# A change to a kernel

A Trainium2 kernel in Tile. Each change is traced through the code before it is run; then its result is given, and at the end why.

## The inputs

From the reference program:

~~~python
D_MODEL = 1024
BATCH = 1
SEQ = 2048
DEPTH = 1
HY_WIDTH = 512
HY_GROUPS = 8
HY_ORDER = 2
HY_EMB = 33
HY_BANDS = (HY_EMB - 1) // 2
HY_FILT_HIDDEN = 64
HY_FAST_DECAY = 0.3
HY_SLOW_DECAY = 1.5
HY_DECAY_TARGET = 1e-2
HY_MAX_DECAY = math.log(HY_DECAY_TARGET) / HY_FAST_DECAY
HY_MIN_DECAY = math.log(HY_DECAY_TARGET) / HY_SLOW_DECAY
HY_COLS = 3 * HY_WIDTH
RW_WIDTH = 512
RW_HEAD = 64
RW_HEADS = RW_WIDTH // RW_HEAD
RW_LORA_W = 64
RW_LORA_A = 64
RW_LORA_G = 128
RW_GN_EPS = 64e-5
RW_SIZES = [RW_WIDTH, RW_WIDTH, RW_WIDTH, RW_LORA_W, RW_LORA_W, RW_LORA_A, RW_LORA_A, RW_LORA_G]
RW_OFFSETS = [sum(RW_SIZES[:i + 1]) for i in range(len(RW_SIZES) - 1)]
RW_COLS = sum(RW_SIZES)
GATE_COLS = 2 * D_MODEL
IN_COLS = HY_COLS + RW_COLS + GATE_COLS
FFN_HIDDEN = ((8 * D_MODEL + 3 * 256 - 1) // (3 * 256)) * 256
DN_ALPHA = (2.0 * DEPTH) ** 0.25
DN_BETA = (8.0 * DEPTH) ** -0.25
LN_EPS = 1e-5
kernel_name = "hyena_rwkv7_gated_hybrid_encoder_layer"
~~~

The reference program's inputs, by name, type and shape:

~~~text
x: float32 [1, 2048, 1024]
w_in: float32 [1, 1024, 5504]
hy_conv_w: float32 [1, 3, 1536]
hy_conv_b: float32 [1, 1536]
hy_filt_w1: float32 [1, 33, 64]
hy_filt_b1: float32 [1, 64]
hy_filt_w2: float32 [1, 64, 64]
hy_filt_b2: float32 [1, 64]
hy_filt_w3: float32 [1, 64, 64]
hy_filt_b3: float32 [1, 64]
hy_filt_w4: float32 [1, 64, 2048]
hy_sin_freq: float32 [1, 3, 64]
hy_skip: float32 [1, 2, 512]
rw_mu: float32 [1, 1920]
rw_w0: float32 [1, 2, 512]
rw_w2: float32 [1, 2, 64, 512]
rw_a0: float32 [1, 2, 512]
rw_a2: float32 [1, 2, 64, 512]
rw_g2: float32 [1, 128, 512]
rw_k_k: float32 [1, 512]
rw_k_a: float32 [1, 512]
rw_r_k: float32 [1, 8, 64]
rw_gn_w: float32 [1, 512]
rw_gn_b: float32 [1, 512]
w_hy_out: float32 [1, 512, 1024]
w_rw_out: float32 [1, 512, 1024]
w_o: float32 [1, 1024, 1024]
ln1_w: float32 [1, 1024]
ln1_b: float32 [1, 1024]
ffn_w_gate: float32 [1, 1024, 2816]
ffn_w_up: float32 [1, 1024, 2816]
ffn_w_down: float32 [1, 2816, 1024]
ln2_w: float32 [1, 1024]
ln2_b: float32 [1, 1024]
~~~

## The kernel

This version passes the check below. Parts that the changes do not touch are left out, as marked.

~~~python
import math
import numpy as np
import concourse.bass as bass
import concourse.tile as tile
from concourse import mybir
F32 = mybir.dt.float32
F32R = mybir.dt.float32r
AF = mybir.ActivationFunctionType
ALU = mybir.AluOpType
PSUM = bass.MemoryType.PSUM
DRAM = bass.MemoryType.DRAM
P = 128
L = 2048
D = 1024
KT = D // P
NB = L // 512
NIN = 43
HT = 4
HP = 4
CH = 64
NCH = L // CH
# ... lines 22 to 26 left out
PB = 512
def fft_consts():
# ... lines 29 to 32 left out
    F = np.zeros((32, 128, 2, 2, 32))
    G = np.zeros((32, 2, 2, 32, 64))
# ... lines 35 to 49 left out
    F = F.reshape(32, 128, 128).transpose(1, 0, 2)
    G = G.reshape(32, 128, 64).transpose(1, 0, 2)
# ... lines 52 to 72 left out
    def bd(a, b):
        m = np.zeros((128, 128))
        m[:64, :64] = a.reshape(64, 64)
        m[64:, 64:] = b.reshape(64, 64)
        return m
    M = np.stack([bd(sp, gen), bd(sA, iA), bd(sB, iB), bd(gen, gen), bd(iA, iA), bd(iB, iB)], 1)
    return F, G, M
def shape_consts():
    f = np.float32
    F, G, M = fft_consts()
    Fz = np.concatenate([F[:64, 0::2], F[:64, 1::2]], 0)
    out = {"c_F": F, "c_Fz": Fz, "c_G": G, "c_M": M, "c_ident": np.eye(128)}
    p = np.arange(128)
    ind8 = np.zeros((128, HP, 8))
    for hp in range(HP):
# ... lines 88 to 93 stand in the diff
    i = np.arange(64)
    row, col = i[:, None], i[None, :]
    mb = [row < col, row < col]
    mk = [row < col, row > 63 - col]
    rb = [row <= col, 63 - row >= col]
    rk = [row <= col, row >= col]
    even = lambda b, k: np.stack([np.concatenate([k[d], b[d]], 0) for d in range(2)], 1)
    odd = lambda b, k: np.stack([np.concatenate([b[d], k[d]], 0) for d in range(2)], 1)
    out["c_maskA"] = np.stack([even(mb, mk), odd(mb, mk)], 1)
    out["c_maskR"] = np.stack([even(rb, rk), odd(rb, rk)], 1)
    t = np.linspace(0.0, 1.0, L, dtype=f)
    w = (f(2.0 * math.pi) * np.arange(L, dtype=f) / f(L)).astype(f)
# ... lines 106 to 112 left out
    out["c_feats"] = np.concatenate([feats[fwd.reshape(-1)].T, feats[bwd.reshape(-1)].T], 0)
    out["c_tcol"] = -np.concatenate([t[fwd].T, t[bwd].T], 0)
# ... lines 115 to 118 left out
    e0[0, 0] = 1
    out["c_e0"] = e0
    return {k: np.ascontiguousarray(v, dtype=f) for k, v in out.items()}
def lay_out(a):
    g = lambda n: np.asarray(a[n])[0]
    def cols(w, kt, n):
        return w.reshape(kt, P, n, P).transpose(2, 1, 0, 3)
    def vec(v):
        return v.reshape(-1, P).T
# ... lines 128 to 133 stand in the diff
        "x": x,
        "w_in": cols(g("w_in"), KT, NIN),
        "conv_w": g("hy_conv_w").reshape(3, 12, P).transpose(2, 1, 0),
        "conv_b": vec(g("hy_conv_b")),
        "fw1": g("hy_filt_w1"), "fw2": g("hy_filt_w2"), "fw3": g("hy_filt_w3"),
        "fb": np.stack([g("hy_filt_b1"), g("hy_filt_b2"), g("hy_filt_b3")], 1),
        "fsf": g("hy_sin_freq").T,
        "fw4": g("hy_filt_w4").reshape(64, 2, 2, 512),
        "skip": g("hy_skip").reshape(1, 2, 512),
        "mu": vec(g("rw_mu")),
# ... lines 144 to 150 stand in the diff
        "fg": cols(g("ffn_w_gate"), KT, NF), "fu": cols(g("ffn_w_up"), KT, NF),
        "fd": g("ffn_w_down").reshape(NF, P, D),
    }
    o = {k: np.ascontiguousarray(v) for k, v in o.items()}
    o.update(shape_consts())
    return o
class Layer:
    def __init__(self, tc, ins, out, dbg=None):
        self.tc, self.nc, self.i, self.out = tc, tc.nc, ins, out
        self.dbg = dbg or {}
    def split(self, hi, lo, src):
        nc = self.nc
        nc.scalar.copy(hi, src)
        nc.vector.tensor_tensor(out=lo, in0=src, in1=hi.bitcast(F32), op=ALU.subtract)
    def mm3(self, ps, ah, al, bh, bl, start, stop):
        mm = self.nc.tensor.matmul
        mm(ps, ah, bh, start=start, stop=False)
        mm(ps, ah, bl, start=False, stop=False)
        mm(ps, al, bh, start=False, stop=stop)
    def load(self, pool, name, shape=None, q=None):
        src = self.i[name]
        t = pool.tile(list(shape or src.shape), F32, name="k_" + name)
        (q or self.nc.sync).dma_start(t, src)
        return t
    def sin_layer(self, pool, dst, src_ps, b, sf):
# ... lines 176 to 179 left out
        nc.vector.tensor_scalar(out=arg, in0=src_ps, scalar1=b, scalar2=sf, op0=ALU.add, op1=ALU.mult)
        magic = 1.5 * 2.0 ** 23
        nc.vector.tensor_scalar(out=kf, in0=arg, scalar1=1.0 / (2 * math.pi), scalar2=magic, op0=ALU.mult, op1=ALU.add)
        nc.vector.tensor_scalar(out=kf, in0=kf, scalar1=magic, scalar2=None, op0=ALU.subtract)
# ... lines 184 to 186 left out
        for c in (c1, c2, c3):
            nc.vector.scalar_tensor_tensor(out=arg, in0=kf, scalar=-c, in1=arg, op0=ALU.mult, op1=ALU.add)
        nc.vector.tensor_scalar(out=arg, in0=arg, scalar1=3.1415925, scalar2=-3.1415925, op0=ALU.min, op1=ALU.max)
        nc.scalar.activation(dst, arg, AF.Sin)
    def build(self):
        tc, nc = self.tc, self.nc
        with tc.tile_pool(name="dr", bufs=1, space=DRAM) as dr, tc.tile_pool(name="keep", bufs=1) as keep:
            T = lambda n, s: dr.tile(s, F32, name=n)
            self.ident = self.load(keep, "c_ident")
            self.H3d = T("H3d", [P, 32, P])
            self.ud = T("ud", [27, P, L])
            self.gated = T("gated", [16, P, L])
            self.ABd = T("ABd", [2, NCH, P, HP, 256])
            self.Vd = T("Vd", [L, 512])
# ... lines 201 to 211 stand in the diff
                    self.project()
                    self.chain()
                self.hyena()
            self.merge()
            self.ffn()
    def filter_mlp(self, s, ps):
        nc, i = self.nc, self.i
        feats = self.load(s, "c_feats")
        w1 = s.tile([66, P], F32, name="w1")
# ... lines 221 to 224 left out
        for w in (w1, w2, w3):
            nc.vector.memset(w, 0.0)
        nc.sync.dma_start(w1[0:33, 0:64], i["fw1"])
        nc.sync.dma_start(w1[33:66, 64:128], i["fw1"])
# ... lines 229 to 236 left out
        for b in range(4):
# ... lines 238 to 245 left out
            hv = h.rearrange("p (a b) -> p a b", a=8)
# ... lines 247 to 279 left out
    def dense(self, jobs, xs, nxt=None):
        nxt = nxt or self.weights(jobs[0][0])
        for n, (ct, blocks) in enumerate(jobs):
            w = nxt
            if n + 1 < len(jobs):
                nxt = self.weights(jobs[n + 1][0])
            for b in blocks:
                yield from self.block(ct, b, *w, xs)
    def project(self):
        tc, nc, i = self.tc, self.nc, self.i
        ur = (24, 25, 26, 16, 17, 18, 19, 12, 20, 13, 21, 14, 22, 15, 23)
        def weave(main, total, side, work):
            done = 0.0
            at = 0.0
            for t in main:
                done += t
                while side is not None and at * total < done * work:
                    d = next(side, None)
                    if d is None:
                        side = None
# ... lines 300 to 304 left out
        with tc.tile_pool(name="xp2", bufs=1) as xp2, tc.manual_schedule(engines={mybir.EngineType.PE}):
# ... lines 306 to 316 left out
            with tc.tile_pool(name="mlp", bufs=1) as s, tc.tile_pool(name="mlpp", bufs=2, space=PSUM) as ps:
# ... lines 318 to 320 left out
            with tc.tile_pool(name="prep", bufs=1) as sp, tc.tile_pool(name="prepp", bufs=1, space=PSUM) as pp:
                self.prep_consts(sp)
                weave(self.dense([(ct, (2, 3)) for ct in ur], xs), 155.0, self.prep(sp, pp, 0), 64.0)
                def rest():
                    for b in (1, 2, 3):
                        yield from self.prep(sp, pp, b)
                cts = [*range(12), *range(27, NIN)]
                weave(self.dense([(ct, (2, 3)) for ct in cts], xs), 285.0, rest(), 192.0)
        self.x1 = xs[1]
    def prep_consts(self, s):
        nc = self.nc
        self.mu = self.load(s, "mu")
        self.om = s.tile([P, 15], F32, name="om")
        self.hm = s.tile([P, 15], F32, name="hm")
        nc.vector.tensor_scalar(out=self.om, in0=self.mu, scalar1=-1.0, scalar2=1.0, op0=ALU.mult, op1=ALU.add)
        nc.vector.tensor_scalar(out=self.hm, in0=self.mu, scalar1=0.5, scalar2=None, op0=ALU.mult)
        self.w0 = self.load(s, "w0")
        self.a0 = self.load(s, "a0")
        for t in (self.w0, self.a0):
            nc.vector.tensor_scalar(out=t, in0=t, scalar1=0.5, scalar2=None, op0=ALU.mult)
        self.w2 = self.load(s, "w2")
        self.a2 = self.load(s, "a2")
        self.k_k = self.load(s, "k_k")
        ka = self.load(s, "k_a")
        self.ka_h = s.tile([P, HP], F32, name="ka_h")
        self.ka_1 = s.tile([P, HP], F32, name="ka_1")
        nc.vector.tensor_scalar(out=self.ka_h, in0=ka, scalar1=0.5, scalar2=None, op0=ALU.mult)
        nc.vector.tensor_scalar(out=self.ka_1, in0=ka, scalar1=-0.5, scalar2=1.0, op0=ALU.mult, op1=ALU.add)
# ... lines 349 to 356 stand in the diff
        nc = self.nc
        u = s.tile([P, PB + 2], F32, name="u", tag="u", bufs=2)
        lo, hi = (1 if b == 0 else 0), (PB + 1 if b == L // PB - 1 else PB + 2)
        if b == 0:
            nc.vector.memset(u[:, 0:1], 0.0)
        if b == L // PB - 1:
            nc.vector.memset(u[:, PB + 1:PB + 2], 0.0)
        nc.sync.dma_start(u[:, lo:hi], self.ud[ct, :, PB * b - 1 + lo:PB * b - 1 + hi])
        o = s.tile([P, PB], F32, name=tag, tag=tag, bufs=bufs)
        c = ct - 12
        t = s.tile([P, PB], F32, name="sh", tag="sh", bufs=1)
        nc.vector.tensor_tensor(out=t, in0=u[:, 0:PB], in1=u[:, 2:PB + 2], op=ALU.add)
        nc.scalar.activation(o, u[:, 1:PB + 1], AF.Copy, scale=self.om[:, c:c + 1])
        nc.vector.scalar_tensor_tensor(out=o, in0=t, scalar=self.hm[:, c:c + 1], in1=o, op0=ALU.mult, op1=ALU.add)
        return o
    def prep(self, s, ps, b):
        nc = self.nc
        NC = PB // CH
        tt, ts, stt, act, mm = (nc.vector.tensor_tensor, nc.vector.tensor_scalar, nc.vector.scalar_tensor_tensor,
                                nc.scalar.activation, nc.tensor.matmul)
        def pt():
            return ps.tile([P, PB], F32, name="pp", tag="pp", bufs=3)
        ks = []
        for hp in range(HP):
            ks.append(self.shifted(s, 16 + hp, b, f"k{hp}"))
        yield 4.5
        ssq = ps.tile([8, PB], F32, name="ssq", tag="ssq", bufs=1)
        for hp in range(HP):
            sq = s.tile([P, PB], F32, name="sq", tag="t1", bufs=1)
            act(sq, ks[hp], AF.Square, scale=self.k_k[:, hp:hp + 1])
            if hp == 1:
                yield 0.5
            mm(ssq, self.ind8[:, hp], sq, start=hp == 0, stop=hp == HP - 1)
        rn = s.tile([8, PB], F32, name="rn", tag="rn")
        act(rn, ssq, AF.Sqrt)
        ts(out=rn, in0=rn, scalar1=1e-12, scalar2=None, op0=ALU.max)
        nc.vector.reciprocal(out=rn, in_=rn)
        wd = self.shifted(s, 24, b, "wd")
        act(wd, wd, AF.Tanh)
        ad = self.shifted(s, 25, b, "ad")
        gd = self.shifted(s, 26, b, "gd")
        act(gd, gd, AF.Tanh, scale=0.5)
        ts(out=gd, in0=gd, scalar1=0.5, scalar2=0.5, op0=ALU.mult, op1=ALU.add)
# ... lines 400 to 412 stand in the diff
            nb = pt()
# ... lines 414 to 424 stand in the diff
            nc.scalar.copy(vt[:, :, :, hp], vp[:, 0:PB].rearrange("p (a b v) -> p a b v", b=2, v=64))
            if hp == HP - 1:
                nc.sync.dma_start(self.Vd[PB * b:PB * b + PB].rearrange("(a p) c -> p a c", p=P),
                                  vt.rearrange("p a b h v -> p a (b h v)"))
            ksum = s.tile([P, PB], F32, name="ksum", tag="ksum", bufs=2)
            for d in range(2):
                rows = slice(64 * d, 64 * d + 64)
                dp = pt()
                mm(dp, self.w2[rows, P * hp:P * hp + P], wd[rows], start=True, stop=True)
                ap = pt()
                mm(ap, self.a2[rows, P * hp:P * hp + P], ad[rows], start=True, stop=True)
                sg = s.tile([P, PB], F32, name="sg", tag="sg", bufs=1)
                act(sg, dp, AF.Tanh, bias=self.w0[:, 4 * d + hp:4 * d + hp + 1], scale=0.5)
                act(sg, sg, AF.Copy, scale=0.5, bias=0.5)
                ta = s.tile([P, PB], F32, name="ta", tag="ta", bufs=1)
                act(ta, ap, AF.Tanh, bias=self.a0[:, 4 * d + hp:4 * d + hp + 1], scale=0.5)
                cs = s.tile([P, PB], F32, name="cs", tag="cs", bufs=1)
                nc.vector.tensor_tensor_scan(out=cs, data0=self.smask, data1=sg, initial=0.0, op0=ALU.mult, op1=ALU.add)
                pc = s.tile([P, NC, 65], F32, name="pc", tag="pc", bufs=1)
                cv = cs.rearrange("p (c t) -> p c t", t=CH)
                if d == 0:
                    nc.vector.memset(pc[:, :, 0:1], 0.0)
                    nc.scalar.copy(pc[:, :, 1:65], cv)
# ... lines 448 to 454 left out
                pi = s.tile([P, NC, 64], F32, name="pi", tag="pi", bufs=1)
                act(pi, pc[:, :, o:o + 64], AF.Exp, scale=CDEC)
                e = 64 if d == 0 else 0
                nc.vector.tensor_copy(self.Dk[:, d, hp, NC * b:NC * b + NC], pe[:, :, e])
                AB = s.tile([P, NC, 4, 64], F32, name="AB", tag="AB", bufs=2)
                ch = lambda t: t.rearrange("p (c t) -> p c t", t=CH)
                back = (lambda v: v) if d == 0 else (lambda v: v[:, :, ::-1])
                tt(out=back(AB[:, :, 0]), in0=ch(kk), in1=pe[:, :, d:d + 64], op=ALU.mult)
                tt(out=AB[:, :, 1], in0=ch(r), in1=pe[:, :, o:o + 64], op=ALU.mult)
                tb = s.tile([P, PB], F32, name="tb", tag="tb", bufs=1)
                stt(out=tb, in0=ta, scalar=1.0, in1=kk, op0=ALU.add, op1=ALU.mult)
                kd = ksum if d == 0 else s.tile([P, PB], F32, name="kd", tag="sg", bufs=1)
                act(kd, ta, AF.Identity, scale=self.ka_h[:, hp:hp + 1], bias=self.ka_1[:, hp:hp + 1])
                tt(out=kd, in0=k, in1=kd, op=ALU.mult)
                stt(out=back(AB[:, :, 2]), in0=ch(tb), scalar=-0.5, in1=pi, op0=ALU.mult, op1=ALU.mult)
                tt(out=AB[:, :, 3], in0=ch(kd), in1=pi, op=ALU.mult)
                if d == 1:
                    tt(out=ksum, in0=ksum, in1=kd, op=ALU.add)
                dst = self.ABd[d, NC * b:NC * b + NC, :, hp].rearrange("c p t -> p c t")
                nc.sync.dma_start(dst[64:128], AB[64:128].rearrange("p c a t -> p c (a t)"))
                nc.sync.dma_start(dst[0:64, :, 0:128], AB[0:64, :, 0:2].rearrange("p c a t -> p c (a t)"))
                nc.sync.dma_start(dst[0:64, :, 128:192], AB[0:64, :, 3])
# ... lines 477 to 483 stand in the diff
        tc, nc, i = self.tc, self.nc, self.i
        mm, tt, ts = nc.tensor.matmul, nc.vector.tensor_tensor, nc.vector.tensor_scalar
        NG = 8
# ... lines 487 to 497 stand in the diff
            Xs = []
            for k in range(2):
                X = s.tile([P, 32, 64], F32, name=f"X{k}")
                nc.gpsimd.memset(X[32:64, :, 0:32], 0.0)
                nc.gpsimd.memset(X[96:128, :, 0:32], 0.0)
                Xs.append(X)
            row = [slice(0, 64), slice(64, 128)]
            opp = [slice(64, 128), slice(0, 64)]
            quads = [(64 * (1 - j) + 32 * k, j, k) for j in range(2) for k in range(2)]
            up = [slice(64, 96), slice(0, 32)]
            dn = [slice(96, 128), slice(32, 64)]
            hv = lambda a: a.rearrange("p (h v) -> p h v", h=HP)
            def place(n):
                d, m = divmod(n, NCH)
                return d, (m if d == 0 else NCH - 1 - m)
            def pg(name, shape):
                return ps.tile(list(shape), F32, name=name, tag="pg", bufs=2)
            grp = {}
            def masked(out, p, m):
                tt(out=out, in0=p, in1=m.unsqueeze(1).broadcast_to([P, HP, 64]), op=ALU.mult)
            def begin(g):
                grp[g] = dict(G=s.tile([P, 2, 32, 64], F32, name="G1", tag="G1", bufs=2), Gr=[None] * NG)
            def gram(g, st):
                d, c = place(g * NG + st)
                AB = s.tile([P, HP, 256], F32, name="ABp", tag="ABp", bufs=2)
                nc.sync.dma_start(AB, self.ABd[d, c])
                Gr = s.tile([P, 2, HP, 64], F32, name="Gr", tag="Gr", bufs=14)
                p = [pg("pG", (P, HP, P)), pg("pG", (P, HP, P))]
                for hp in range(HP):
                    for j in range(2):
                        mm(p[j][:, hp], AB[row[j], hp, 128:256], AB[row[j], hp, 0:128], start=True, stop=True)
                        yield 0.217
                for j in range(2):
                    masked(grp[g]["G"][:, j, HP * st:HP * st + HP], p[j][:, :, 0:64], mA[:, j, d])
                    masked(Gr[:, j], p[j][:, :, 64:128], mR[:, j, d])
                grp[g]["Gr"][st] = Gr
            def invert(g):
                G, X = grp[g]["G"], Xs[g % 2]
                N = s.tile([P, 32, 32], F32, name="N", tag="N", bufs=1)
                W = s.tile([P, 32, 32], F32, name="W", tag="W", bufs=1)
                nc.gpsimd.memset(W, 0.0)
                nc.gpsimd.memset(W.rearrange("p a b -> p (a b)")[:, 0:1024:33], 1.0)
                for r0, j, k in quads:
                    q = slice(r0, r0 + 32)
                    nc.vector.transpose(N[q].rearrange("p s t -> p t s"),
                                        G[q, j, :, 32 * k:32 * k + 32].rearrange("p n t -> p t n"))
                for m in range(31):
                    a, b = m + 1, 31 - m
                    tmp = s.tile([P, 272], F32, name="tmp", tag="tmp", bufs=1)
                    tv = tmp[:, 0:a * b].rearrange("p (a b) -> p a b", a=a)
                    tt(out=tv, in0=W[:, 0:a, m:m + 1].broadcast_to([P, a, b]),
                       in1=N[:, m:m + 1, m + 1:32].broadcast_to([P, a, b]), op=ALU.mult)
                    tt(out=W[:, 0:a, m + 1:32], in0=W[:, 0:a, m + 1:32], in1=tv, op=ALU.add)
                XT = s.tile([P, 32, 32], F32, name="XT", tag="N", bufs=1)
                for r0, j, k in quads:
                    q = slice(r0, r0 + 32)
                    nc.vector.transpose(X[q, :, 32 * k:32 * k + 32].rearrange("p n j -> p j n"),
                                        W[q].rearrange("p i j -> p j i"))
# ... lines 556 to 584 stand in the diff
                AB = s.tile([P, HP, 256], F32, name="AB", tag="AB", bufs=3)
                nc.sync.dma_start(AB, self.ABd[d, c])
                SV = s.tile([P, 2, HP, 64], F32, name="SV", tag="SV", bufs=3)
                for j in range(2):
                    nc.sync.dma_start(SV[row[j], j], hv(self.Vd[64 * c:64 * c + 64, 256 * j:256 * j + 256]))
                ins[n] = AB, SV
            def token_major(n):
                p = pg("pT", (P, HP, P))
                for hp in range(HP):
                    nc.tensor.transpose(p[:, hp], ins[n][0][:, hp, 128:256], self.ident)
                    yield 0.11
                T2s[n] = s.tile([P, HP, P], F32, name="T2", tag="T2", bufs=2)
                nc.scalar.copy(T2s[n], p)
            def step(n):
                d, c = place(n)
                g, st = divmod(n, NG)
                G, Gr, X = grp[g]["G"], grp[g]["Gr"][st], Xs[g % 2]
                if n % NCH == 0:
# ... lines 603 to 605 left out
                AB, SV = ins.pop(n)
# ... lines 607 to 620 left out
                nc.scalar.copy(SV[opp[0], 0], p[opp[0]])
                nc.vector.tensor_copy(SV[opp[1], 1], p[opp[1]])
                yield 0.22
                pd = ps.tile([P, HP, 64], F32, name="pD", tag="pD", bufs=1)
                for hp in range(HP):
                    for j in range(2):
                        mm(pd[row[j], hp], T2[:, hp, row[j]], SV[:, j, hp], start=True, stop=True)
                S1 = s.tile([P, HP, 64], F32, name="S", tag="S", bufs=2)
                tt(out=S1, in0=pd, in1=S, op=ALU.add)
                tt(out=S1, in0=S1, in1=self.Dk[:, d, :, c:c + 1].broadcast_to([P, HP, 64]), op=ALU.mult)
                state[0] = S1
                yield 0.22
                Y = ps.tile([P, HP, 64], F32, name="pY", tag="pY", bufs=1)
                for hp in range(HP):
                    for j in range(2):
                        o = Y[row[j], hp]
                        mm(o, AB[row[j], hp, 64:128], S[row[j], hp], start=True, stop=False)
                        mm(o, Gr[:, j, hp], SV[:, j, hp], start=False, stop=True)
                    if hp == 1:
                        yield 0.1
                if d == 0:
                    ye = s.tile([P, HP, 64], F32, name="ye", tag="ye", bufs=2)
# ... lines 643 to 784 stand in the diff
        with tc.tile_pool(name="hy", bufs=1) as s, tc.tile_pool(name="hyp", bufs=2, space=PSUM) as ps:
            cw = self.load(s, "conv_w")
            cb = self.load(s, "conv_b")
            tcol = self.load(s, "c_tcol")
            e0 = self.load(s, "c_e0")
            def short(ct, o):
                for b in range(NB):
                    u = s.tile([P, 514], F32, name="cu", tag="cu", bufs=2)
                    lo, hi = (1 if b == 0 else 0), (513 if b == NB - 1 else 514)
# ... lines 794 to 797 left out
                    nc.sync.dma_start(u[:, lo:hi], self.ud[ct, :, 512 * b - 1 + lo:512 * b - 1 + hi])
                    ob = o[:, 512 * b:512 * b + 512]
                    nc.scalar.activation(ob, u[:, 1:513], AF.Identity, scale=cw[:, ct, 1:2], bias=cb[:, ct:ct + 1])
                    for j in (0, 2):
                        stt(out=ob, in0=u[:, j:j + 512], scalar=cw[:, ct, j:j + 1], in1=ob, op0=ALU.mult, op1=ALU.add)
# ... lines 803 to 814 left out
            def row(name):
# ... lines 816 to 825 left out
            def turn(U):
                V = s.tile([P, 32, P], F32, name="V", tag="post", bufs=3)
                for q in range(4):
                    sl = slice(32 * q, 32 * q + 32)
# ... lines 830 to 848 left out
                    p = ps.tile([P, 4, P], F32, name="pg", tag="pf")
# ... lines 850 to 868 left out
            def fwd(z):
                U = pre("Uz")
                Uv = U.rearrange("p (q b) c -> p b q c", b=2)
                for q in range(4):
                    for par in range(2):
                        rw = slice(64 * par, 64 * par + 64)
# ... lines 875 to 884 left out
            def product(Vf, Vz):
                Q = pre("Q")
                AB = {}
# ... lines 888 to 895 left out
                def load(q):
                    p = step3(Vf, q)
                    H = s.tile([P, 4, P], F32, name="H", tag="H", bufs=2)
                    nc.scalar.copy(H, p)
                    Hs = s.tile([P, 4, P], F32, name="Hs", tag="Hs", bufs=2)
                    for blk in range(4):
                        a, b = 32 * blk, 32 * (blk ^ 1)
                        nc.sync.dma_start(Hs[b:b + 32], H[a:a + 32])
                    return H, Hs
# ... lines 905 to 928 left out
            with tc.manual_schedule(engines={mybir.EngineType.PE}):
# ... lines 930 to 934 left out
                for c in range(HT):
                    for o in range(2):
                        if o == 0:
                            fill = chainof(turned(x1o, x1), filt(c, 1))
                        elif c + 1 < HT:
                            zn = zt("z")
                            vo = short(c + 1, row("co"))
                            fill = chainof(turned(vo, zn), filt(c + 1, 0))
                        else:
                            fill = iter(())
# ... lines 945 to 961 left out
                                p = ps.tile([P, 8, 64], F32, name="py", tag="po")
# ... lines 963 to 974 left out
    def merge(self):
        tc, nc, i = self.tc, self.nc, self.i
        stt = nc.vector.scalar_tensor_tensor
        with tc.tile_pool(name="mg", bufs=1) as s, tc.tile_pool(name="mgp", bufs=2, space=PSUM) as ps:
            ys = {}
            for n, src in (("h", self.yhd), ("r", self.yrd)):
                for b in range(NB):
                    raw = s.tile([P, 4, 512], F32, name="yraw", tag="yraw", bufs=2)
                    nc.sync.dma_start(raw, src[:, :, 512 * b:512 * b + 512].rearrange("c p t -> p c t"))
                    hi = s.tile([P, 4, 512], F32R, name=f"y{n}h{b}")
                    lo = s.tile([P, 4, 512], F32R, name=f"y{n}l{b}")
                    self.split(hi, lo, raw)
                    ys[n, b] = hi, lo
            for dt in range(8):
                w = {}
                for n, src in (("h", "w_hy"), ("r", "w_rw")):
                    raw = s.tile([P, 4, P], F32, name="wr", tag="wr", bufs=3)
                    nc.sync.dma_start(raw, i[src][dt])
                    hi = s.tile([P, 4, P], F32R, name="wmh", tag="wmh" + n, bufs=2)
                    lo = s.tile([P, 4, P], F32R, name="wml", tag="wml" + n, bufs=2)
# ... lines 995 to 1010 left out
        with tc.tile_pool(name="wo", bufs=1) as s, tc.tile_pool(name="wop", bufs=3, space=PSUM) as ps:
# ... lines 1012 to 1018 left out
            for b in range(NB):
# ... lines 1020 to 1026 left out
                for t in range(4):
                    tk = 4 * b + t
                    tl = slice(P * t, P * t + P)
# ... lines 1030 to 1045 left out
    def norm(self, s, z):
        nc = self.nc
        st = s.tile([P, 2, 6], F32, name="bst", tag="bst", bufs=2)
# ... lines 1049 to 1058 left out
    def ffn(self):
        tc, nc, i = self.tc, self.nc, self.i
        with tc.tile_pool(name="ff", bufs=1) as s, tc.tile_pool(name="ffp", bufs=2, space=PSUM) as ps:
            self.ln_consts(s, "ln2")
            for half in range(2):
                acc = []
                xs = []
                for b in range(2):
                    xh = s.tile([P, KT, 512], F32R, name="fxh", tag=f"fxh{b}")
                    xl = s.tile([P, KT, 512], F32R, name="fxl", tag=f"fxl{b}")
                    for t in range(4):
# ... lines 1070 to 1075 left out
                        for q in range(2):
# ... lines 1077 to 1080 left out
                            hi, lo = (v[:, 4 * q:4 * q + 4, P * t:P * t + P] for v in (xh, xl))
# ... lines 1082 to 1084 left out
                pend = None
                def down(hs):
                    for t in range(8):
                        p = ps.tile([P, 2, 512], F32, name="pd", tag="pd")
                        tl = slice(P * t, P * t + P)
# ... lines 1090 to 1094 left out
                for f in range(NF):
                    w = {}
                    for n in ("fg", "fu", "fd"):
                        raw = s.tile([P, D], F32, name="raw", tag="raw", bufs=3)
                        nc.sync.dma_start(raw, i[n][f].rearrange("p k c -> p (k c)") if n != "fd" else i[n][f])
                        hi = s.tile([P, D], F32R, name="fwh", tag="fwh" + n, bufs=2)
                        lo = s.tile([P, D], F32R, name="fwl", tag="fwl" + n, bufs=2)
# ... lines 1102 to 1105 left out
                    for b in range(2):
                        xh, xl = xs[b]
                        pgt = ps.tile([P, 512], F32, name="pg", tag="pg")
# ... lines 1109 to 1117 left out
                        sl = slice(512 * b, 512 * b + 512)
# ... lines 1119 to 1121 left out
                    pend = hh, hl, w["fd"][0], w["fd"][1]
# ... lines 1123 to 1140 left out
~~~

## The check

Each version is built for the chip and then run in the instruction-level simulator with its race detector on. The run must end, and the outputs must be finite and agree with the reference within bounds. A version can fail by a data race, a semaphore race, a deadlock, NaN or inf, wrong values, a read of memory that it has not written, or a refusal by the build. The simulator fills memory that was never written with NaN and refuses most reads of bytes that still belong to an earlier tile. Tile gives a tile its slot at its first write; tiles of one tag take their slots in the order in which the code first writes them, while other ready work may be reordered; a deadlock over slots is found when the kernel is built. The race detector takes semaphore waits and drains, with what follows from them, as order. Queue order serves between TensorE's matmuls and transposes, except in the row-tile case below; on another engine it does not order a compute instruction's write after an earlier compute instruction's read, whatever the distance. It also counts as data races, when nothing orders them, two engines on one PSUM bank and 32-partition quadrant, reads included; two matmuls from different row tiles of one tiling mode into one bank and quadrant; and two Pool instructions in which different Q7 cores both read or both write the same 16 partitions, the cores being counted from each operand's start partition. A wait on an engine's compute instruction covers its earlier compute instructions. Most reads of SBUF or PSUM bytes last written under another tensor's name are refused, padding included.

## Change 1, to the kernel above

~~~diff
--- before.py
+++ after.py
@@ -88,6 +88,7 @@
         ind8[p, hp, hp * 2 + p // 64] = 1
     out["c_ind8"] = ind8
     out["c_ind8T"] = ind8.transpose(2, 1, 0)
+    out["c_bones"] = (p[:, None] // 64 == p[None, :] // 64)
     sm = np.ones((128, 512))
     sm[:, ::CH] = 0
     out["c_smask"] = sm
@@ -128,6 +129,8 @@
     def heads(v):
         n = v.shape[-1] // 64
         return v.reshape(v.shape[:-1] + (n // 2, 2, 64)).swapaxes(-3, -2).reshape(v.shape)
+    def chan(v):
+        return v.reshape(2, 2, 2, 64).transpose(1, 3, 0, 2).reshape(P, 4)
     x = np.asarray(a["x"])[0]
     o = {
         "xT": x.T.reshape(KT, P, L).transpose(1, 0, 2),
@@ -144,7 +147,7 @@
         "w0": vec(g("rw_w0")), "a0": vec(g("rw_a0")),
         "w2": g("rw_w2").reshape(P, 512), "a2": g("rw_a2").reshape(P, 512), "g2": heads(g("rw_g2")),
         "k_k": vec(g("rw_k_k")), "k_a": vec(g("rw_k_a")), "r_k": vec(g("rw_r_k").reshape(-1)),
-        "gn_w": heads(g("rw_gn_w")).reshape(2, 256), "gn_b": heads(g("rw_gn_b")).reshape(2, 256),
+        "gn_w": chan(g("rw_gn_w")), "gn_b": chan(g("rw_gn_b")),
         "w_hy": cols(g("w_hy_out"), 4, 8), "w_rw": cols(g("w_rw_out").reshape(2, 2, 2, 64, D).swapaxes(1, 2).reshape(512, D), 4, 8),
         "w_o": g("w_o").reshape(KT, P, D).transpose(1, 0, 2),
         "ln1_w": g("ln1_w"), "ln1_b": g("ln1_b"), "ln2_w": g("ln2_w"), "ln2_b": g("ln2_b"),
@@ -201,11 +204,11 @@
             self.gsd = T("gsd", [P, L])
             self.Yd = T("Yd", [NCH, P, 256])
             self.yhd = T("yhd", [HT, P, L])
+            self.bond = T("bond", [HP, P, L])
             self.yrd = T("yrd", [HP, P, L])
             self.mixd = T("mixd", [KT, P, L])
             self.x1d = T("x1d", [L, D])
             self.Dk = keep.tile([P, 2, HP, NCH], F32, name="Dk")
-            self.bns = keep.tile([P, NCH, HP], F32, name="bns")
             with tc.tile_pool(name="xp1", bufs=1) as self.xp1:
                 with tc.tile_pool(name="wp", bufs=1) as self.wp, \
                         tc.tile_pool(name="accp", bufs=2, space=PSUM) as self.accp:
@@ -349,8 +352,7 @@
         self.r_k = self.load(s, "r_k")
         self.ind8 = self.load(s, "c_ind8")
         self.ind8T = self.load(s, "c_ind8T")
-        self.ones = s.tile([P, 1], F32, name="ones")
-        nc.vector.memset(self.ones, 1.0)
+        self.bones = self.load(s, "c_bones")
         self.smask = s.tile([P, PB], F32, name="smask")
         self.nc.sync.dma_start(self.smask, self.i["c_smask"][:, 0:PB])
     def shifted(self, s, ct, b, tag, bufs=1):
@@ -400,13 +402,14 @@
         nc.sync.dma_start(self.gsd[:, PB * b:PB * b + PB], gd)
         yield 5.5
         vt = s.tile([P, PB // P, 2, HP, 64], F32, name="vt", tag="vt", bufs=1)
-        def bonus(hp, kr):
-            bp = ps.tile([P, NC], F32, name="bp", tag="bp", bufs=1)
-            for c in range(NC):
-                for j in range(2):
-                    rw = slice(64 * j, 64 * j + 64)
-                    mm(bp[rw, c:c + 1], kr[rw, CH * c:CH * c + CH], self.ones[rw], start=True, stop=True)
-            nc.scalar.copy(self.bns[:, NC * b:NC * b + NC, hp], bp)
+        def bonus(hp, kr, v):
+            bp = pt()
+            mm(bp, self.bones, kr, start=True, stop=True)
+            bt = s.tile([P, PB], F32, name="bt", tag="t1", bufs=1)
+            tt(out=bt, in0=bp, in1=v, op=ALU.mult)
+            k, h = divmod(hp, 2)
+            for j in range(2):
+                nc.sync.dma_start(self.bond[2 * k + j, 64 * h:64 * h + 64, PB * b:PB * b + PB], bt[64 * j:64 * j + 64])
         pend = None
         for hp in range(HP):
             k = ks[hp]
@@ -414,11 +417,12 @@
             mm(nb, self.ind8T[:, hp], rn, start=True, stop=True)
             kk = s.tile([P, PB], F32, name="kk", tag="kk", bufs=1)
             stt(out=kk, in0=k, scalar=self.k_k[:, hp:hp + 1], in1=nb, op0=ALU.mult, op1=ALU.mult)
-            v = self.shifted(s, 20 + hp, b, "v")
             r = self.shifted(s, 12 + hp, b, "r")
-            yield 2.5
+            yield 1.7
             if pend:
                 bonus(*pend)
+            v = self.shifted(s, 20 + hp, b, "v")
+            yield 1.7
             vp = pt()
             for q in range(PB // P):
                 nc.tensor.transpose(vp[:, P * q:P * q + P], v[:, P * q:P * q + P], self.ident)
@@ -477,7 +481,7 @@
                 nc.sync.dma_start(dst[0:64, :, 192:256], AB[0:64, :, 2])
                 yield 5.0
             stt(out=ksum, in0=r, scalar=self.r_k[:, hp:hp + 1], in1=ksum, op0=ALU.mult, op1=ALU.mult)
-            pend = hp, ksum
+            pend = hp, ksum, v
         yield 1.0
         bonus(*pend)
     def chain(self):
@@ -487,11 +491,8 @@
         with tc.tile_pool(name="ch", bufs=1) as s, tc.tile_pool(name="chp", bufs=1, space=PSUM) as ps:
             mA = self.load(s, "c_maskA")
             mR = self.load(s, "c_maskR")
-            gw = s.tile([P, 256], F32, name="gw")
-            gb = s.tile([P, 256], F32, name="gb")
-            for t, n in ((gw, "gn_w"), (gb, "gn_b")):
-                for j in range(2):
-                    nc.sync.dma_start(t[64 * j:64 * j + 64], i[n][j:j + 1].broadcast_to([64, 256]))
+            gw = self.load(s, "gn_w")
+            gb = self.load(s, "gn_b")
             g2 = self.load(s, "g2")
             eps = s.tile([P, 1], F32, name="eps")
             nc.vector.memset(eps, GN_EPS)
@@ -556,29 +557,25 @@
                     if k == 0:
                         nc.vector.transpose(XT[q].rearrange("p n i -> p i n"), W[q])
                 grp[g]["XT"] = XT
-            def finish(g):
+            def finish(g, hb):
                 G, XT, X = grp[g]["G"], grp[g]["XT"], Xs[g % 2]
-                for hb in range(2):
-                    sl = slice(16 * hb, 16 * hb + 16)
-                    p1 = pg("pW1", (P, 16, 32))
-                    for n in range(16):
-                        for j in range(2):
-                            mm(p1[dn[j], n], G[up[j], j, 16 * hb + n, 32:64], XT[up[j], 16 * hb + n], start=True, stop=True)
-                        yield 0.06
-                    w1 = s.tile([P, 16, 32], F32, name="w1", tag="w1", bufs=2)
-                    nc.scalar.copy(w1[dn[0]], p1[dn[0]])
-                    nc.vector.tensor_copy(w1[dn[1]], p1[dn[1]])
-                    grp[g][hb] = w1
-                for hb in range(2):
-                    sl = slice(16 * hb, 16 * hb + 16)
-                    w1 = grp[g][hb]
-                    p2 = pg("pW2", (P, 16, 32))
-                    for n in range(16):
-                        for j in range(2):
-                            mm(p2[up[j], n], w1[dn[j], n], X[dn[j], 16 * hb + n, 32:64], start=True, stop=True)
-                        yield 0.06
-                    nc.scalar.copy(X[up[0], sl, 32:64], p2[up[0]])
-                    nc.vector.tensor_copy(X[up[1], sl, 32:64], p2[up[1]])
+                sl = slice(16 * hb, 16 * hb + 16)
+                p1 = pg("pW1", (P, 16, 32))
+                for n in range(16):
+                    for j in range(2):
+                        mm(p1[dn[j], n], G[up[j], j, 16 * hb + n, 32:64], XT[up[j], 16 * hb + n], start=True, stop=True)
+                    yield 0.06
+                w1 = s.tile([P, 16, 32], F32, name="w1", tag="w1", bufs=2)
+                nc.scalar.copy(w1[dn[0]], p1[dn[0]])
+                nc.vector.tensor_copy(w1[dn[1]], p1[dn[1]])
+                yield 0.06
+                p2 = pg("pW2", (P, 16, 32))
+                for n in range(16):
+                    for j in range(2):
+                        mm(p2[up[j], n], w1[dn[j], n], X[dn[j], 16 * hb + n, 32:64], start=True, stop=True)
+                    yield 0.06
+                nc.scalar.copy(X[up[0], sl, 32:64], p2[up[0]])
+                nc.vector.tensor_copy(X[up[1], sl, 32:64], p2[up[1]])
             ins, T2s, state = {}, {}, [None]
             def fetch(n):
                 d, c = place(n)
@@ -643,142 +640,145 @@
                     nc.scalar.copy(ye, Y)
                     nc.sync.dma_start(hv(self.Yd[c]), ye)
                 else:
-                    normed(c, Y, SV)
+                    normed(c, Y)
                 yield 0.24
             out, ys = {}, {}
-            def normed(c, Y, SV):
-                bc = lambda a: a.unsqueeze(2).broadcast_to([a.shape[0], HP, 64])
+            def normed(c, Y):
+                act = nc.scalar.activation
                 y = s.tile([P, HP, 64], F32, name="y", tag="ye", bufs=2)
                 nc.sync.dma_start(y, hv(self.Yd[c]))
-                gs = s.tile([P, 64], F32, name="gs", tag="gs", bufs=2)
-                nc.sync.dma_start(gs, self.gsd[:, 64 * c:64 * c + 64])
                 tt(out=y, in0=Y, in1=y, op=ALU.add)
-                st = s.tile([P, HP], F32, name="st", tag="st", bufs=2)
-                nc.vector.tensor_reduce(out=st, in_=y, axis=mybir.AxisListType.X, op=ALU.add)
-                ts(out=st, in0=st, scalar1=1.0 / 64, scalar2=None, op0=ALU.mult)
-                tt(out=y, in0=y, in1=bc(st), op=ALU.subtract)
+                nm = s.tile([P, HP], F32, name="nm", tag="nm", bufs=2)
+                nc.vector.tensor_reduce(out=nm, in_=y, axis=mybir.AxisListType.X, op=ALU.add)
+                ts(out=nm, in0=nm, scalar1=-1.0 / 64, scalar2=None, op0=ALU.mult)
                 sq = s.tile([P, HP, 64], F32, name="sq", tag="sq", bufs=1)
-                nc.scalar.activation(sq, y, AF.Square)
                 vr = s.tile([P, HP], F32, name="vr", tag="vr", bufs=2)
-                nc.vector.tensor_reduce(out=vr, in_=sq, axis=mybir.AxisListType.X, op=ALU.add)
-                nc.scalar.activation(vr, vr, AF.Sqrt, scale=1.0 / 64, bias=eps)
+                for h in range(HP):
+                    act(sq[:, h], y[:, h], AF.Square, bias=nm[:, h:h + 1], accum_out=vr[:, h:h + 1])
+                act(vr, vr, AF.Sqrt, scale=1.0 / 64, bias=eps)
                 nc.vector.reciprocal(out=vr, in_=vr)
-                tt(out=y, in0=y, in1=bc(vr), op=ALU.mult)
-                tt(out=y, in0=y, in1=hv(gw), op=ALU.mult)
-                tt(out=y, in0=y, in1=hv(gb), op=ALU.add)
-                for j in range(2):
-                    tt(out=sq[row[j]], in0=SV[row[j], j], in1=bc(self.bns[row[j], c]), op=ALU.mult)
-                tt(out=y, in0=y, in1=sq, op=ALU.add)
-                ys[c] = y, gs
-            def gated(c):
-                y, gs = ys.pop(c)
-                p = pg("pgg", (P, HP, 64))
-                for j in range(2):
-                    mm(p[row[j]], gs, hv(g2[:, 256 * j:256 * j + 256]), start=True, stop=True)
-                    yield 0.43
-                tt(out=y, in0=p, in1=y, op=ALU.mult)
+                tt(out=nm, in0=nm, in1=vr, op=ALU.mult)
+                for h in range(HP):
+                    act(y[:, h], y[:, h], AF.Identity, scale=vr[:, h:h + 1], bias=nm[:, h:h + 1])
                 ys[c] = y
             def channel_major(c):
-                p = pg("pgt", (P, 2, P))
+                p = pg("pgt", (P, 2, 2, 64))
                 yf = ys.pop(c).rearrange("p h v -> p (h v)")
                 for k in range(2):
-                    nc.tensor.transpose(p[:, k], yf[:, P * k:P * k + P], self.ident)
+                    nc.tensor.transpose(p[:, k].rearrange("p j t -> p (j t)"), yf[:, P * k:P * k + P], self.ident)
                     yield 0.11
                 h = c % 2
                 if h == 1:
-                    out[0] = s.tile([P, 2, 2, 2, 64], F32, name="yo", tag="yo", bufs=2)
-                nc.scalar.copy(out[0][:, :, :, h], p.rearrange("p k (j t) -> p k j t", j=2))
-                if h == 0:
-                    nc.sync.dma_start(self.yrd[:, :, 64 * c:64 * c + 128].rearrange("c p t -> p c t"),
-                                      out[0].rearrange("p k j h t -> p (k j) (h t)"))
+                    out[0] = s.tile([P, 4, 2, 64], F32, name="yo", tag="yo", bufs=2)
+                yo = out[0]
+                for k in range(4):
+                    nc.scalar.activation(yo[:, k, h], p[:, k // 2, k % 2], AF.Identity, scale=gw[:, k:k + 1], bias=gb[:, k:k + 1])
+            def gated(c):
+                tl = slice(64 * c, 64 * c + 128)
+                yo = out[0].rearrange("p k h t -> p k (h t)")
+                gs = s.tile([P, P], F32, name="gs", tag="gs", bufs=1)
+                nc.sync.dma_start(gs, self.gsd[:, tl])
+                bn = s.tile([P, 4, P], F32, name="bn", tag="bn", bufs=1)
+                nc.sync.dma_start(bn, self.bond[:, :, tl].rearrange("c p t -> p c t"))
+                tt(out=yo, in0=yo, in1=bn, op=ALU.add)
+                p = pg("pgg", (P, 4, P))
+                for k in range(4):
+                    mm(p[:, k], g2[:, 256 * (k % 2) + 128 * (k // 2):][:, 0:128], gs, start=True, stop=True)
+                    yield 0.22
+                tt(out=yo, in0=p, in1=yo, op=ALU.mult)
+                nc.sync.dma_start(self.yrd[:, :, tl].rearrange("c p t -> p c t"), yo)
             xs = {1: self.x1}
             def columns():
                 for b in (1, 0):
                     if b == 0:
                         xs[0] = self.load_x(self.xp1, 0, 1)
-                        yield None
+                        yield -22.0
                     yield from self.dense([(ct, (b,)) for ct in (*range(12), *range(27, NIN))], xs)
             more, left = columns(), [5.16 * 56]
-            class Weave:
-                aux, hold = [], 0.0
-                def dense(w, need):
-                    while need > 0 and w.hold <= 0:
-                        t = next(more, 0)
-                        if t == 0:
-                            left[0] = 0
-                            return
+            N = 2 * NCH
+            LAST = N - 4
+            def beside(n, make=True):
+                g, st = divmod(n, NG)
+                parts = []
+                if n + 1 < N:
+                    parts.append((0.44, lambda: token_major(n + 1)))
+                if n > NCH:
+                    parts.append((0.22, lambda: channel_major(place(n - 1)[1])))
+                if n > NCH + 2 and n % 2:
+                    parts.append((0.87, lambda: gated(place(n - 2)[1])))
+                if g + 1 < N // NG:
+                    if st < 2:
+                        parts += [(1.74, lambda k=k: gram(g + 1, k)) for k in range(4 * st, 4 * st + 4)]
+                    if st >= 6:
+                        parts.insert(0, (2.0, lambda: finish(g + 1, st - 6)))
+                return sum(t for t, _ in parts), [f() for _, f in parts] if make else None
+            costs = [beside(n, False)[0] for n in range(N)]
+            def share(n):
+                if n >= LAST:
+                    return 0.0
+                lo, hi = 0.0, 100.0
+                for _ in range(30):
+                    lv = 0.5 * (lo + hi)
+                    if sum(max(lv - x, 2.0) for x in costs[n:LAST]) < left[0]:
+                        lo = lv
+                    else:
+                        hi = lv
+                return max(lo - costs[n], 2.0)
+            hold = [0.0]
+            def main():
+                while True:
+                    t = next(more, None) if hold[0] <= 0 else None
+                    if t is None:
+                        return
+                    if t < 0:
+                        hold[0] = -t
+                        return
+                    left[0] -= t
+                    yield t
+            def fill(need, aux, cost):
+                d, a = main(), 0.0
+                did = 0.0
+                while did < need or a < cost:
+                    t = None
+                    if did < need and (a >= cost or did * cost <= a * need):
+                        t = next(d, None)
                         if t is None:
-                            w.hold = 22.0
-                            return
-                        need -= t
-                        left[0] -= t
-                def side(w, need):
-                    while need > 0 and w.aux:
-                        t = next(w.aux[0], None)
-                        if t is None:
-                            w.aux.pop(0)
+                            did = need
                         else:
-                            need -= t
-            wv = Weave()
-            N = 2 * NCH
+                            did += t
+                        continue
+                    if not aux:
+                        a = cost
+                        continue
+                    t = next(aux[0], None)
+                    if t is None:
+                        aux.pop(0)
+                    else:
+                        a += t
             with tc.manual_schedule(engines={mybir.EngineType.PE}):
                 begin(0)
-                wv.dense(6)
-                for st in range(NG):
-                    for t in gram(0, st):
-                        pass
-                    wv.dense(1.5)
-                invert(0)
                 fetch(0)
                 fetch(1)
-                wv.dense(50)
-                wv.aux = [finish(0), token_major(0)]
-                wv.side(1e9)
-                wv.dense(3)
+                fill(18.0, [gram(0, st) for st in range(NG)], 14.0)
+                invert(0)
+                fill(36.0, [], 0.0)
+                fill(8.0, [token_major(0), finish(0, 0), finish(0, 1)], 1e9)
                 for n in range(N):
                     g, st = divmod(n, NG)
-                    aux = []
-                    cost = 0
-                    if n + 1 < N:
-                        aux.append(token_major(n + 1))
-                        cost += 0.44
-                    if g + 1 < N // NG:
-                        if st == 0:
-                            begin(g + 1)
-                        for k in ((0, 1, 2), (3, 4, 5), (6, 7))[st] if st < 3 else ():
-                            aux.append(gram(g + 1, k))
-                            cost += 1.74
-                        if st == 7:
-                            aux.insert(0, finish(g + 1))
-                            cost += 3.9
-                    if n > NCH:
-                        c = place(n - 1)[1]
-                        aux += [gated(c)]
-                        cost += 0.86
-                    if n > NCH + 1:
-                        c = place(n - 2)[1]
-                        aux.insert(0, channel_major(c))
-                        cost += 0.22
-                    wv.aux = aux
+                    if st == 0 and g + 1 < N // NG:
+                        begin(g + 1)
+                    cost, aux = beside(n)
+                    sh = share(n)
                     if n + 2 < N:
                         fetch(n + 2)
-                    share = left[0] / max(N - 4 - n, 1)
-                    total = share + cost
                     for need in step(n):
-                        wv.dense(share * need)
-                        wv.side(cost * need)
-                        wv.hold -= max(total * need, 2.0)
-                    wv.side(1e9)
-                    if st == 3 and g + 1 < N // NG:
+                        fill(sh * need, aux, cost * need)
+                        hold[0] -= max((sh + cost) * need, 2.0)
+                    fill(0.0, aux, 1e9)
+                    if st == 1 and g + 1 < N // NG:
                         invert(g + 1)
-                for c in (1, 0):
-                    if c == 0:
-                        wv.aux = [gated(0)]
-                        wv.side(1e9)
-                    wv.aux = [channel_major(c)]
-                    wv.side(1e9)
-                wv.hold = 0
-                wv.dense(1e9)
+                hold[0] = 0.0
+                fill(1e9, [channel_major(0), gated(0)], 1e9)
     def hyena(self):
         tc, nc, i = self.tc, self.nc, self.i
         mm, tt, stt = nc.tensor.matmul, nc.vector.tensor_tensor, nc.vector.scalar_tensor_tensor
~~~

### Trace

1. Hunks in diff order.
   - `c_bones`: a [128,128] constant. `chan`: `gn_w`, `gn_b` become [128,4].
   - DRAM `bond` [4,128,2048] is added; SBUF `bns` is dropped.
   - `prep_consts`: `bones` replaces `ones`.
   - `prep`: `bonus` uses `pt()` (PSUM tag `pp`, 3 slots), `bt` in tag `t1`, and two DMAs to `bond`; tag `bp` goes. The load of `v` moves after `bonus(*pend)`, and `pend` carries `v`.
   - `chain`: `gw`, `gb` are loaded as [128,4].
   - `finish(g, hb)` does one half per call.
   - `normed` is rewritten on ScalarE; `channel_major` applies gn scale and bias into `yo` (tag `yo`, 2 slots); `gated` now works on a pair of chunks, with `gs`, `bn` in one slot each.
   - The weaving is rewritten: `beside`, `share`, `main`, `fill`.

2. Is `c_bones` legal and right? It is boolean, but `np.ascontiguousarray(v, dtype=f)` makes it float32. `mm(bp, self.bones, kr, ...)` gives, for row p and token t, the sum of `kr` over the 64 rows of p's head. Output is 512 fp32, one bank, which the Trainium skill's PSUM page allows. `tt(out=bt, in0=bp, in1=v)` has one PSUM input.

3. Does the pending `v` survive? Tag `v` has one slot. For hp=1, `bonus` reads v0 before `self.shifted(s, 20 + hp, b, "v")` writes v1, so the slot's release does not depend on later code. At hp=3 the trailing `bonus(*pend)` reads v3 before the next block writes. `bt` in `t1` follows the last `sq` of the block and precedes the next. `ksum` has two slots. No slot cycle arises here.

4. Do the channel orders agree? For hp = 2k+h, `bond[2 * k + j, 64 * h:...]` takes rows 64j of `bt`. `chan` reshapes the channel into (k,h,j,i) and gives row 64h+i, column 2k+j. In `channel_major`, columns of `yf[:, 128k:]` are 64h+v and rows are 64j+t, so p[:,k,j] has row 64h+v and block 2k+j. `g2` columns are 256j+64hp+v; for output k'=2k+j the slice starts at 256j+128k, e.g. 384 for k'=3, ending at 512. All four agree with `w_rw`'s (k,j,h,i). Every row and column of `bond` is written over hp, j and b.

5. Is `normed` the same arithmetic? `nm` is minus the mean; Square with that bias, summed by `accum_out`, gives the variance sum; Sqrt with scale 1/64 and eps, then reciprocal, gives rstd; `nm` times rstd is the bias of Identity. The per-channel affine follows in `channel_major`. Each `vr` column is written before the Sqrt reads all four.

6. Could the earlier grams stall on `Gr`'s 14 slots? At st=1 of a group, k=4..7 are made. Allocation index 14 (k=6) reuses st=0's slot, already read; index 15 (k=7) needs st=1's `Gr`, read by the Y matmuls of the running step. For n=1 the cost is 0.44+4·1.74=7.4. Gram 7's `masked` comes after about 7.38 of side work. Before the step's final `yield 0.24`, the fills reach about 0.76·7.4=5.6 plus an overshoot below 0.217 per yield, so at most about 6.5 if the hidden yields bring the total to 1. On that reading the write follows the Y matmuls. Some step lines are left out, so this rests on the visible yields.

7. Are `finish` halves in place before use? `invert(g + 1)` runs after st=1; `finish(g+1, 0)` at st=6 and `finish(g+1, 1)` at st=7, each drained by `fill(0.0, aux, 1e9)` before step n+1 of the new group. For group 0 both run in the preamble fill. p1 is evacuated before p2, each holding one `pg` slot.

8. Which `yo` does `gated` use? `gated` takes `yo = out[0].rearrange(...)` when its body starts, not when `f()` creates the generator. NCH is 32 and N is 64; `place(32)` is chunk 31, `place(33)` chunk 30, `place(34)` chunk 29.
   - n=33: `n > NCH` gives `channel_major(31)`; h=1, so `out[0]` becomes tile A and A's h=1 half is written.
   - n=34: `channel_major(30)`, h=0, fills A's other half. n is even, so no `gated`.
   - n=35: `place(34)` gives `channel_major(29)`; then `n > NCH + 2 and n % 2` gives `gated(30)`.

9. In what order do those two run at n=35? `parts` appends `channel_major` first and `gated` second. `fill` works only on `aux[0]` and pops it at its end: `t = next(aux[0], None)` / `aux.pop(0)`. So `channel_major(29)` runs to its end first. Chunk 29 is odd, so `out[0] = s.tile([P, 4, 2, 64], ...)` makes tile B, and the four activations write only `yo[:, k, 1]`. Then `gated(30)` starts and finds `out[0]` = B.

10. What does that read? `tt(out=yo, in0=yo, in1=bn, op=ALU.add)` reads all [128,4,128] of B. Columns h=0, 64 of each 128, have no writer under tile B: `channel_major(28)` writes them only at n=36. B is the second tile of a two-slot tag, so its bytes were never written, or were last written by a tile of an earlier pool. Either way it is a read of bytes B has not written. No schedule can supply them, since the only writer comes later in the program.

11. A middle and the last trip. At n=37, `channel_major(27)` makes tile C before `gated(28)` runs, which repeats the fault, now on A's old slot. At n=63, `channel_major(1)` makes a tile before `gated(2)`. Only the closing `[channel_major(0), gated(0)]` pairs properly. A's contents for chunks 30 and 31 are never stored, so values would also be wrong: tokens 1920 to 2047 of `yrd` get B's data.

12. Remaining places. `gs` and `bn` are each read before their next load. The `pgg` tile is 512 fp32, one bank, four single-matmul groups on disjoint columns. `fill` ends when aux is empty, through `a = cost`, and when `main` returns, through `did = need`, so the Python loop terminates.

13. Weighing. The order of `channel_major` and `gated` in `parts` is a certain fault on every schedule, first met at n=35, in the add of `bn`. The `Gr` slot pressure is only a possible one and appears to hold. The forecast is a read of the unwritten half of tile `yo`; NaN or wrong values would be what follows if that read were let through.

Verdict before the run: it reads memory that it has not written, or goes out of bounds (chance of passing: 4 in 100).

### Result

The version read memory that it had not written, or went out of bounds.

~~~text
RuntimeError: Attempt to read data for sbuf tensor yo_12277 (id: 1640) accessed memory that's potentially conflicting with
  - AB_5746 (line 463, 
~~~

## Trying a fix

Steps 9 and 10 found this: `yo_12277` is the `yo` tile with an unwritten half. `AB_5746 (line 463,` is the `AB` tile in `prep`, whose bytes it reuses; the message is cut there. A repair must give `gated` its own pair's tile.

~~~diff
--- before.py
+++ after.py
@@ -670,11 +670,11 @@
                 h = c % 2
                 if h == 1:
-                    out[0] = s.tile([P, 4, 2, 64], F32, name="yo", tag="yo", bufs=2)
-                yo = out[0]
+                    out[c // 2] = s.tile([P, 4, 2, 64], F32, name="yo", tag="yo", bufs=2)
+                yo = out[c // 2]
                 for k in range(4):
                     nc.scalar.activation(yo[:, k, h], p[:, k // 2, k % 2], AF.Identity, scale=gw[:, k:k + 1], bias=gb[:, k:k + 1])
             def gated(c):
                 tl = slice(64 * c, 64 * c + 128)
-                yo = out[0].rearrange("p k h t -> p k (h t)")
+                yo = out.pop(c // 2).rearrange("p k h t -> p k (h t)")
                 gs = s.tile([P, P], F32, name="gs", tag="gs", bufs=1)
                 nc.sync.dma_start(gs, self.gsd[:, tl])
~~~

Chunks 31 and 30 share key 15, so `gated(30)` takes the tile both halves of which are written; the closing pair uses key 0. Two `yo` slots suffice: the third tile is first written at n=37, after `gated(30)` at n=35 has issued its store. Space and TensorE order are unchanged, and the failing version already got through the build. A wrong value or race that the stop hid remains possible, but the channel orders agree. Chance of passing: 88 in 100.

The patched version passed the check.

The run confirms that, with one `yo` tile per pair, the check no longer meets the unwritten half; the patched version was not run on a chip. The patch cures the fault: the add now takes the tile both of whose halves were written. It gives up no overlap and no part of the change, and keeps the order of the generators. That the named `AB` is `prep`'s agrees with a count of the lines.

## Why change 1 failed

The rule comes from the check: most reads of bytes that still belong to an earlier tile are refused, this add's included, and a slot handed over at a first write holds, outside the bytes of that write, nothing that the new tile has written. Before the change, `channel_major` itself stored the pair at h = 0, before the next odd chunk replaced `out[0]`, and `gated` worked on `ys[c]`, one chunk at a time.

A chip would be harmed too (not run): by the code, the pair of chunks 30 and 31 is never stored, and leftover bytes enter `yrd`.

The trace in hindsight. The forecast was right, and by the true cause; steps 8 to 10 decided it and hold. One side remark is false: step 11 says the closing `[channel_major(0), gated(0)]` "pairs properly", but `gated(2)` at n=63 has by then already changed that tile's h = 1 half in place, so `gated(0)` would gate chunk 1 twice. Step 10 left open whether the bytes were never written or came from "a tile of an earlier pool"; the message settles the latter. Step 6, on the 14 `Gr` slots, rested partly on left-out lines of `step`; the patched version leaves that code alone and passed, which settles it for the check. The wrong values of step 11 belong to the same fault, and the patched version does not have them.

To carry over. When generators share a mutable holder such as `out[0]` and a change reorders their list, check when each body binds the holder and run the list by hand for the first trip in which both run, to see whether the consumer still meets the filled tile.
